# A change to a kernel

A Trainium2 kernel in raw Bass. Each change is traced through the code before it is run; then its result is given, and at the end why.

## The inputs

From the reference program:

~~~python
D_MODEL = 1024
BATCH = 1
SEQ = 1024
DEPTH = 1
D_MIX = D_MODEL
SB_HEAD_DIM = 64
D_SB = D_MIX // 2
SB_HEADS = D_SB // SB_HEAD_DIM
BLOCK_Q = 128
D_LRU = D_MIX // 4
LRU_BLOCKS = 4
LRU_BLOCK = D_LRU // LRU_BLOCKS
LRU_CONV_WIDTH = 4
LRU_C = 8.0
D_CONF = D_MIX // 4
CONF_CONV_WIDTH = 31
D_IN = 3 * D_SB + 2 * D_LRU + 2 * D_CONF
N_GROUPS = 4
EXPERTS_PER_GROUP = 8
N_EXPERTS = N_GROUPS * EXPERTS_PER_GROUP
TOP_K_FINE = 2
D_EXPERT = D_MODEL // 2
MOE_BLOCK = 256
EPS = 1e-6
DEPTH_2 = 2
GRID_W = 64
CTX_LEN = 256
DEEPNORM_ALPHA = (2 * DEPTH_2) ** 0.25
DEEPNORM_BETA = (8 * DEPTH_2) ** -0.25
LN_EPS = 1e-6
N_EVEN = (DEPTH_2 + 1) // 2
N_ODD = DEPTH_2 // 2
GLA_HEADS = 4
GLA_DK = 64
GLA_DV = 128
GLA_QK_W = GLA_HEADS * GLA_DK
GLA_V_W = GLA_HEADS * GLA_DV
GLA_GATE_RANK = 16
GLA_TAU = 16.0
GLA_CHUNK = 64
MLA_HEADS = 8
MLA_NOPE = 64
MLA_ROPE = 32
MLA_V = 64
MLA_Q_RANK = 256
MLA_KV_RANK = 128
MLA_V_W = MLA_HEADS * MLA_V
MLA_SCALE = (MLA_NOPE + MLA_ROPE) ** -0.5
def setup_inputs(seed=0):
    out = dict(first_inputs(seed))
    for name, value in second_inputs(seed + 1).items():
        if name != "x":
            out[name + "_2"] = value
    return out
def setup_inputs(seed=0):
    import zlib
    import numpy as np
    out = dict(_drawn_inputs(seed))
    spreads = {}
    factors = {'k_norm_g': 2.785,
     'lru_ba': 8.0,
     'lru_bx': 6.201,
     'conf_ln_b': 4.255,
     'conf_pw_b': 2.903,
     'ctx_2': 8.0,
     'c_ctx_2': 4.153,
     'ada_b_2': 5.148,
     'gla_b_2': 8.0,
     'gla_norm_g_2': 8.0,
     'mla_q_norm_g_2': 8.0,
     'mla_w_uq_2': 6.905,
     'mla_kv_norm_g_2': 8.0,
     'sgu_b_2': 4.841}
    for name, (base, spread) in spreads.items():
        noise = np.random.default_rng([zlib.crc32(name.encode()), seed]).standard_normal(out[name].shape)
        drawn = base * np.exp(spread * noise) if base else spread * noise
        out[name] = jnp.asarray(drawn.astype(out[name].dtype))
    for name, factor in factors.items():
        out[name] = (out[name] * factor).astype(out[name].dtype)
    return out
~~~

## The kernel

This version passes the check below. Parts that the changes do not touch are left out, as marked.

~~~python
from contextlib import ExitStack
import concourse.bass as bass
from concourse import mybir
F32 = mybir.dt.float32
F32R = mybir.dt.float32r
I32 = mybir.dt.int32
U32 = mybir.dt.uint32
ALU = mybir.AluOpType
ACT = mybir.ActivationFunctionType
AX = mybir.AxisListType.X
ADD, SUB, MUL, MAX, MIN = ALU.add, ALU.subtract, ALU.mult, ALU.max, ALU.min
EPS = 1e-6
# ... lines 13 to 16 left out
    def up(self, *key):
        self.n += self.step
        assert not Signal.settled or self.count[key] == self.n, (self.sem, key)
        self.count[key] = self.n
        return self.sem, self.step
    def at(self, *key):
        return self.sem, self.count[key] if Signal.settled else self.count.get(key, 0)
# ... lines 24 to 26 left out
    def up(self, *key):
        return self.base.up(self.stage, *key)
    def at(self, *key):
        return self.base.at(self.stage, *key)
# ... lines 31 to 42 left out
    def wait_ge(self, sem, value):
        if value > self.had.get(id(sem), 0):
            self.had[id(sem)] = value
            self.e.wait_ge(sem, value)
# ... lines 47 to 49 left out
class Ring:
    def __init__(self, banks):
        self.banks, self.bank, self.before, self.empty = banks, {}, {}, {}
        self.start()
    def start(self):
        self.at, self.held = {}, {}
    def take(self, key, order):
        n = self.at.get(order, 0)
        self.at[order] = n + 1
        return self.take_bank(key, order[n % len(order)])
    def take_bank(self, key, b):
        self.bank[key] = b
        self.before[key] = self.held.get(b)
        self.held[b] = key
        return self.banks[b]
    def ps(self, *key):
        return self.banks[self.bank[key]]
# ... lines 67 to 72 left out
        self.hi, self.lo = hi, lo
T = 1024
NT = 8
# ... lines 76 to 118 left out
def build(nc, A, out):
    constants_at = {}
    at = 0
# ... lines 122 to 128 left out
    with ctx:
        MEM = ctx.enter_context(nc.sbuf_tensor("mem", [128, 401 * K4 // 2], F32))
        mem_at = nc.sbuf_base - 401 * K4 * 2
        CS = ctx.enter_context(nc.sbuf_tensor("cst", [128, NC - 256], F32))
        SM = ctx.enter_context(nc.sbuf_tensor("small", [128, 534], F32))
        PSM = ctx.enter_context(nc.psum_tensor("psm", [128, 8, 512], F32))
        PB = Ring([PSM[:, i, :] for i in range(8)])
# ... lines 136 to 142 left out
        def mem(kb, shape, p=128):
            n = 1
            for s in shape:
                n *= s
            o = round(kb * K4)
            ap = MEM[0:p, o:o + n]
            if len(shape) == 2:
                ap = ap.rearrange("p (a b) -> p a b", a=shape[0])
            if len(shape) == 3:
                ap = ap.rearrange("p (a b c) -> p a b c", a=shape[0], b=shape[1])
            return ap
        rounds = {}
        def rounded(kb, n):
            if (kb, n) not in rounds:
                rounds[kb, n] = nc.alloc_sbuf_tensor_at(f"r{len(rounds)}", [128, n], F32R,
                                                        offset=mem_at + round(kb * 1024))[:, :]
            return rounds[kb, n]
        def cst(name):
            o, n = constants_at[name]
            return CS[:, o:o + n]
# ... lines 163 to 168 left out
        def mm(p, o, l, r, start, stop):
            return p.e.matmul(o, l, r, start=start, stop=stop, skip_group_check=True)
        def mm3(p, o, l, r, c, ls, rs, first, last):
            mm(p, o, l.hi[c][:, ls], r.hi[c][:, rs], first, False)
            mm(p, o, l.hi[c][:, ls], r.lo[c][:, rs], False, False)
            return mm(p, o, l.lo[c][:, ls], r.hi[c][:, rs], False, last)
        ALL = (0, 1, 2, 3, 4, 5, 6, 7)
        def take(p, *key, order=ALL):
            ps = PB.take(key, order)
            for count in PB.emptied(*key):
                p.wait_ge(*count)
            return ps
        def take_bank(p, b, *key):
            ps = PB.take_bank(key, b)
            for count in PB.emptied(*key):
                p.wait_ge(*count)
            return ps
# ... lines 186 to 191 left out
        LN_EXP = "natural_log_exp_and_others"
# ... lines 193 to 197 left out
        TB = 184.5
        xs = A["x"][0].rearrange("(t p) d -> p t d", p=128)
        class Pieces:
# ... lines 201 to 210 left out
            def rows(self, kb, srcs, R, n):
                w = R // 2 * n
                hi, lo = [], []
# ... lines 214 to 242 left out
            def split_scalar(self, p, i):
# ... lines 244 to 246 left out
                for q in range(2):
                    h, _ = self.halves(kb, w, q)
                    p.e.activation(h, mem(self.raw(i), [R * n])[:, w * q:w * q + w], ACT.Copy).then_inc(*self.hi_done.up(i, q))
# ... lines 250 to 259 left out
        def piece(kb, src, col, n=256):
# ... lines 261 to 283 left out
        class Turned:
# ... lines 285 to 309 left out
                    p.then(p.e.tensor_tensor(sq8[:, a:b], mvv[:, a:b, 0], mvv[:, a:b, 0], MUL), self.dve, "sq", q)
# ... lines 311 to 357 left out
            def split_scalar(self, p, half=None, cs=range(8)):
                for q, c, m in self.blocks(half, cs):
# ... lines 360 to 371 left out
                    o.then_inc(*self.act.up("hi", q, c))
# ... lines 373 to 376 left out
            def split_vector(self, p, half=None, cs=range(8)):
                p.wait_ge(*self.dve.at("norm", self.part(half)[-1] // 2 * 2 + 1 if self.n > 1 else 0))
                for q, c, m in self.blocks(half, cs):
# ... lines 380 to 383 left out
                    p.wait_ge(*self.act.at("hi", q, c))
# ... lines 385 to 388 left out
                    o.then_inc(*self.dve.up("lo", q, c))
# ... lines 390 to 396 left out
        ctv = ct.rearrange("p (j r) -> p j r", j=2)
# ... lines 398 to 402 left out
        CDB, CLG, CLB, CPB, LCW, LCB, LBA, LBX, LAM, ONG = 31, 32, 33, 34, 35, 39, 40, 41, 42, 43
# ... lines 404 to 479 left out
        lru_pe, lru_act, lru_dve = sig("lru_pe"), sig("lru_act"), sig("lru_dve")
        conf_pe, conf_act, conf_dve, pw_in = sig("conf_pe"), sig("conf_act"), sig("conf_dve"), load("pw_in")
# ... lines 482 to 484 left out
        def run(steps, n=1):
            for _ in range(n):
                next(steps, None)
# ... lines 488 to 535 left out
        def qk_tail_tensor(p, k):
            ps = take(p, "qs", k, order=SB_)
            p.wait_ge(*in_act.at("sq", k))
            mm(p, ps[:, :], cst("bd64"), sqb[k % 4], True, True).then_inc(*in_pe.up("qs", k))
        SPLIT_AT = {1: 5, 5: 6, 9: 7, 14: 9, 15: 8}
        def project_scalar(p, lru, conf):
# ... lines 542 to 564 left out
            for k, (e, half) in enumerate(QKT):
# ... lines 566 to 568 left out
                p.e.activation(sqb[k % 4], PB.ps("qk", k), ACT.Square).then_inc(*in_act.up("sq", k))
# ... lines 570 to 578 left out
            for i in range(NT):
# ... lines 580 to 582 left out
                p.wait_ge(*lru_dve.at("y", 1))
                p.wait_ge(*lru_pe.at("g", 1, 1, 1))
                p.e.activation(VH[i], PB.ps("v", i), ACT.Copy).then_inc(*in_act.up("v", i))
# ... lines 586 to 592 left out
        def project_vector(p, lru, conf):
# ... lines 594 to 619 left out
            for k, (e, half) in enumerate(QKT):
                if k >= 2:
                    qk_tail_vector(p, k - 2)
                for _ in range(2):
                    run(conf)
# ... lines 625 to 629 left out
            for i in range(NT):
                p.wait_ge(*in_act.at("v", i))
                p.wait_ge(*in_pe.at("qk", 15))
                p.e.tensor_tensor(VL[i], PB.ps("v", i), VH[i].bitcast(F32), SUB).then_inc(*in_dve.up("v", i))
                PB.frees(("v", i), in_dve.at("v", i))
                run(conf, 4)
# ... lines 636 to 644 left out
        LA, LI, LTM = mem(W2 + 8, [1024]), mem(W2 + 12, [1024]), mem(TB + 14, [512])
        def lru_tensor(p):
            yield
            yield
            for j in range(2):
                p.wait_ge(*gates_in.at(1, 3))
                for half in range(2):
                    for g in range(2):
                        ps = take(p, "lg", j, half, g, order=GB_)
                        p.wait_ge(*lru_dve.at("x", j))
# ... lines 655 to 659 left out
        def lru_scalar(p):
            p.wait_ge(*pro_dve.at("ct"))
            p.then(p.e.activation(lt1, ctv[:, :, LAM], ACT.Abs), lru_act, "abs")
# ... lines 663 to 666 left out
            for j in range(2):
                LT = XRP[:, j, 0:1024]
                for half in range(2):
                    for g, (dst, b) in enumerate(((LA, LBA), (LI, LBX))):
                        p.wait_ge(*lru_pe.at("g", j, half, g))
                        if j:
                            p.wait_ge(*lru_dve.at("y", 0))
# ... lines 674 to 678 left out
                p.wait_ge(*lru_dve.at("la"))
                p.wait_ge(*lru_dve.at("x", 1))
                p.then(p.e.activation(LT, LA, ACT.Tanh, scale=la8n[:, j:j + 1]), lru_act, "tanh", j)
                p.e.preload_act_table_set(LN_EXP)
                p.e.activation(LA, LA, ACT.Exp, scale=la8[:, j:j + 1]).then_inc(*lru_act.up("a", j))
                yield
                for half in range(2):
                    t = LT[:, 512 * half:512 * half + 512]
                    if half or j:
                        p.wait_ge(*lru_dve.at("one", *((j, 0) if half else (0, 1))))
# ... lines 689 to 692 left out
                p.wait_ge(*lru_dve.at("one", j, 1))
# ... lines 694 to 696 left out
        def lru_vector(p):
            p.wait_ge(*pro_dve.at("ct"))
            p.then(p.e.tensor_scalar(lt2, ctv[:, :, LAM], -1.0, 0.0, MUL, MAX), lru_dve, "neg")
            p.wait_ge(*lru_act.at("sp"))
            p.then(p.e.tensor_tensor(lt1, lt1, lt2, ADD), lru_dve, "sp")
            p.e.tensor_scalar(la8n, lt1, 8.0, None, MUL).then_inc(*lru_dve.up("lan"))
            p.e.tensor_scalar(la8, lt1, -8.0, None, MUL).then_inc(*lru_dve.up("la"))
            p.wait_ge(*pro_pool.at("xr"))
            for j in range(2):
                p.wait_ge(*in_dve.at("xr", 1, 1))
                p.then(p.e.tensor_scalar(LX[j], XRP[:, j, 3:1027], tap(j, LCW + 3), tap(j, LCB), MUL, ADD), lru_dve, "c3", j)
                for i in range(3):
                    o = p.e.scalar_tensor_tensor(LX[j], XRP[:, j, i:i + 1024], tap(j, LCW + i), LX[j], MUL, ADD)
                    if i < 2:
                        p.then(o, lru_dve, "c", j, i)
                o.then_inc(*lru_dve.up("x", j))
                yield
            for j in range(2):
# ... lines 715 to 717 left out
                for half in range(2):
                    s0 = slice(512 * half, 512 * half + 512)
                    p.wait_ge(*lru_act.at("2t", j, half))
                    p.e.tensor_tensor(LT[:, s0], LT[:, s0], LTM, SUB).then_inc(*lru_dve.up("one", j, half))
# ... lines 722 to 724 left out
                p.then(p.e.tensor_tensor(LT, LT, LI, MUL), lru_dve, "ui", j)
                p.then(p.e.tensor_tensor(LT, LT, LX[j], MUL), lru_dve, "u", j)
                yield
                p.wait_ge(*lru_act.at("a", j))
                p.then(p.e.tensor_tensor_scan(LI, LA, LT, 0.0, MUL, ADD), lru_dve, "h", j)
                p.wait_ge(*in_act.at("xg", 1, 1))
                p.e.tensor_tensor(YB[:, j, :], LI, XG[:, j, :], MUL).then_inc(*lru_dve.up("y", j))
# ... lines 732 to 736 left out
        def conf_tensor(p):
            for _ in range(62):
                yield
            for half in range(2):
                s0 = slice(512 * half, 512 * half + 512)
                cb = take(p, "cm", half, order=AZ)
                p.wait_ge(*conf_dve.at("conv", 1))
                mm(p, cb[:, :], cst("ones"), CA[:, 0, s0], True, False)
                mm(p, cb[:, :], cst("ones"), CA[:, 1, s0], False, True).then_inc(*conf_pe.up("mean", half))
# ... lines 746 to 749 left out
                p.wait_ge(*conf_act.at("sq", half, 1))
                mm(p, cb[:, :], cst("ones"), CQ[:, 0, :], True, False)
                mm(p, cb[:, :], cst("ones"), CQ[:, 1, :], False, True).then_inc(*conf_pe.up("var", half))
# ... lines 753 to 764 left out
        def conf_scalar(p):
            for _ in range(62):
                yield
            for half in range(2):
                s0 = slice(512 * half, 512 * half + 512)
                yield
                yield
                for j in range(2):
# ... lines 773 to 775 left out
                    p.e.activation(CQ[:, j, :], CA[:, j, s0], ACT.Square).then_inc(*conf_act.up("sq", half, j))
# ... lines 777 to 779 left out
                rsqrt(p, CR, PB.ps("cs", half), 256, conf_act, "r", half).then_inc(*conf_act.up("r", half))
                PB.frees(("cs", half), conf_act.at("ln", "r", half))
                yield
                for j in range(2):
                    yield
                    p.wait_ge(*conf_dve.at("ln", half, j))
                    p.e.activation(CQ[:, j, :], CA[:, j, s0], ACT.Sigmoid).then_inc(*conf_act.up("e", half, j))
                    yield
                    yield
                for j in range(2):
                    yield
                    p.wait_ge(*conf_pe.at("pw", half, j))
                    p.e.activation(YC[:, j, s0], PB.ps("cw", half, j), ACT.Identity, bias=tap(j, CPB)
                                   ).then_inc(*conf_act.up("y", half, j))
                    PB.frees(("cw", half, j), conf_act.at("y", half, j))
                    yield
        def conf_vector(p):
# ... lines 797 to 809 left out
            for half in range(2):
                s0 = slice(512 * half, 512 * half + 512)
# ... lines 812 to 821 left out
                for j in range(2):
                    p.wait_ge(*conf_act.at("r", half))
# ... lines 824 to 828 left out
                    p.wait_ge(*conf_act.at("e", half, j))
# ... lines 830 to 836 left out
        YT = mem(32, [8, T])
        KP = [mem(8 * i, [2, 1024]) for i in range(3)]
        RT = [mem(48 + 16 * i, [8, 2, 256]) for i in range(2)]
        DV, DVD = mem(96, [NT, 512]), mem(TB, [NT, 512])
        STEP = rounded(162, 384)
        ITEMS = [(hp, qt) for hp in range(4) for qt in range(8)]
        N_AT = len(ITEMS)
        CHUNK = [(s, c) for s, (hp, qt) in enumerate(ITEMS) for c in range(1 + qt // 4)]
        TURNS = [(s, b) for s, (hp, qt) in enumerate(ITEMS) for b in range(1 + qt // 2)]
        at_pe, at_act, at_dve, at_pool = sig("at_pe"), sig("at_act"), sig("at_dve"), sig("at_pool")
# ... lines 847 to 865 stand in the diff
            for i in range(NT + 1):
                if i < NT:
                    ps = take_bank(p, i % 4, "dv", i)
                    p.wait_ge(*in_dve.at("v", i))
                    mm(p, ps[:, :], STEP[:, 0:128], VH[i], True, False)
                    last = mm(p, ps[:, :], STEP[:, 0:128], VL[i], False, i == 0)
                    if i:
                        mm(p, ps[:, :], STEP[:, 128:256], VH[i - 1], False, False)
                        last = mm(p, ps[:, :], STEP[:, 128:256], VL[i - 1], False, True)
                    last.then_inc(*at_pe.up("dv", i))
                if i:
# ... lines 877 to 879 left out
                    mm(p, ps[:, :], STEP[:, 256:384], VL[i - 1], False, True).then_inc(*at_pe.up("last", i - 1))
        def attention_tensor(p, conf):
            steps_tensor(p)
            for s in range(N_AT + 3):
                if s < N_AT:
                    keys_tensor(p, s)
                run(conf)
                if 0 <= s - 2 < N_AT:
                    turn_left_tensor(p, s - 2)
# ... lines 889 to 894 stand in the diff
            for c in range(1 + qt // 4):
                k, w = CHUNK.index((s, c)), min(512, n - 512 * c)
                if s == 0:
                    p.wait_ge(*in_dve.at("qk", 15))
                pss = [take_bank(p, 2 * (k % 2) + h, "z", k, h) for h in range(2)]
                for h in range(2):
                    q0 = 64 * h
                    last = mm(p, pss[h][:, 0:w], QK[q0:q0 + 64, hp, 128 * qt:128 * qt + 128],
                              QK[q0:q0 + 64, 4 + hp, 512 * c:512 * c + w], True, True)
                last.then_inc(*at_pe.up("z", k))
        def turn_left_tensor(p, s):
            hp, qt = ITEMS[s]
            p.wait_ge(*at_dve.at("left", s, 1))
            for b in range(1 + qt // 2):
                ps = take_bank(p, 4 + TURNS.index((s, b)) % 2, "t", s, b)
# ... lines 910 to 913 left out
                last.then_inc(*at_pe.up("t", s, b))
        def turned_left(s, b):
            return at_act.at("rt", s, b)
        def weighted_tensor(p, s):
# ... lines 918 to 923 left out
            p.wait_ge(*at_dve.at("dvd", 7))
            ps = take_bank(p, 6, "pv", G)
# ... lines 926 to 932 left out
            last.then_inc(*at_pe.up("pv", G))
        def turn_left_copy(p, s):
            hp, qt = ITEMS[s]
            G = s // 2
            for b in range(1 + qt // 2):
                nk = min(2, qt + 1 - 2 * b)
                p.wait_ge(*at_pe.at("t", s, b))
                if G >= 2:
                    p.wait_ge(*at_pe.at("pv", G - 2))
                elif G == 0:
                    p.wait_ge(*in_pe.at("v", 7))
                else:
                    p.wait_ge(*at_pe.at("last", 7))
                p.e.activation(RT[G % 2][:, 2 * b:2 * b + nk, :, 128 * (qt % 2):128 * (qt % 2) + 128],
                               PB.ps("t", s, b)[:, 0:256 * nk].rearrange("p (a h q) -> p a h q", a=nk, h=2), ACT.Copy
                               ).then_inc(*at_act.up("rt", s, b))
                PB.frees(("t", s, b), at_act.at("rt", s, b))
        def attention_scalar(p, conf):
            p.wait_ge(*lru_dve.at("y", 1))
            p.e.activation(STEP[:, 0:256], cst("step"), ACT.Copy)
            p.e.activation(STEP[:, 256:383], cst("step")[:, 129:256], ACT.Copy)
            p.e.activation(STEP[:, 383:384], cst("ident")[:, 127:128], ACT.Copy).then_inc(*at_act.up("step"))
            for i in range(NT):
                p.wait_ge(*at_pe.at("dv", i))
                p.wait_ge(*in_pe.at("v", 7))
                p.e.activation(DV[:, i, :], PB.ps("dv", i), ACT.Copy).then_inc(*at_act.up("dv", i))
            for s in range(N_AT + 3):
                if s < N_AT:
                    keep_scalar(p, s)
                run(conf)
                if 0 <= s - 2 < N_AT:
                    turn_left_copy(p, s - 2)
# ... lines 965 to 972 stand in the diff
            for c in range(1 + qt // 4):
                k, w = CHUNK.index((s, c)), min(512, n - 512 * c)
                p.wait_ge(*at_pe.at("z", k))
                if s >= 3:
                    p.wait_ge(*at_pe.at("t", s - 3, ITEMS[s - 3][1] // 2))
                p.e.activation(KP[s % 3][:, :, 512 * c:512 * c + w], PSM[:, 2 * (k % 2):2 * (k % 2) + 2, 0:w], ACT.Sigmoid, scale=-1.0
                               ).then_inc(*at_act.up("keep", k))
# ... lines 980 to 986 stand in the diff
            p.e.activation(WH[j], WO[j], ACT.Copy).then_inc(*wo_act.up(j))
        def split_wo_vector(p, j):
            p.wait_ge(*wo_act.at(j))
            p.wait_ge(*wo_in[j // 4].at(4 * (j // 4) + 3))
            p.e.tensor_tensor(WL[j], WO[j], WH[j].bitcast(F32), SUB).then_inc(*wo_dve.up(j))
        def attention_vector(p, conf):
            p.e.memset(zero, 0.0).then_inc(*at_dve.up("zero"))
            for i in range(NT):
                p.wait_ge(*at_pe.at("last", i))
                p.e.tensor_copy(DVD[:, i, :], PB.ps("dv", i)).then_inc(*at_dve.up("dvd", i))
                PB.frees(("dv", i), at_dve.at("dvd", i))
            p.wait_ge(*at_dve.at("zero"))
            for s in range(N_AT + 3):
                run(conf)
# ... lines 1001 to 1011 stand in the diff
            p.wait_ge(*at_act.at("keep", CHUNK.index((s, qt // 4))))
            p.wait_ge(*at_pool.at("keep", s))
            for h in range(2):
                keep = KP[s % 3][:, h, 0:n][:, ::-1]
                p.e.tensor_tensor_scan(keep, keep, zero.broadcast_to([128, n]), 1.0, MUL, ADD).then_inc(*at_dve.up("left", s, h))
        def weighted_vector(p, s):
            hp, qt = ITEMS[s]
            g, G = qt // 2, s // 2
            p.wait_ge(*at_pe.at("pv", G))
            p.e.tensor_copy(YT[:, hp, 256 * g:256 * g + 256], PB.ps("pv", G)[:, 0:256]).then_inc(*at_dve.up("y", G))
            PB.frees(("pv", G), at_dve.at("y", G))
        def attention_pool(p):
            conf_pool(p)
            for s in range(N_AT):
                hp, qt = ITEMS[s]
                v = KP[s % 3][:, :, 128 * qt:128 * qt + 128]
# ... lines 1028 to 1035 stand in the diff
        GROUPS = ((4, 6), (6, 8), (0, 4))
# ... lines 1037 to 1105 stand in the diff
                    s_ = slice(512 * q, 512 * q + 512)
                    p.wait_ge(*wo_pe.at(i, q))
# ... lines 1108 to 1114 stand in the diff
        cnd = small(16)
        SCP = mem(192.5, [8, 32])
        BIA = mem(62, [512], p=12)
        ARW = [mem(kb, [512]) for kb in (32, 51.5, 53.5)]
        ADA_AT = [(144, 152), (184.5, 104), (64, 72), (80, 88), (160, 168), (112, 120), (184.5, 176), (64, 72), (80, 88), (160, 168), (112, 120),
                  (184.5, 176)]
        cond_in, bias_in, ada_out = load("cond_in"), load("ada_bias_in"), load("ada_out")
        ada_pe, ada_act, ada_pool_ = sig("ada_pe"), sig("ada_act"), sig("ada_pool")
        def ada_pool(p):
            p.e.dma_start(cnd[:, 0:8], A["c_2"][0].rearrange("(p c) -> p c", c=8)).then_inc(*cond_in.up("c"))
            p.e.dma_start(cnd[:, 8:16], A["c_ctx_2"].rearrange("(p c) -> p c", c=8)).then_inc(*cond_in.up("all"))
            p.wait_ge(*on_pe.at("sum", 1, 2))
# ... lines 1127 to 1149 left out
        def ada_sync(p):
            p.wait_ge(*on_dve.at("y", 1, 3))
            ada_fetch(p, 0)
            p.wait_ge(*on_pe.at("sum", 1, 2))
# ... lines 1154 to 1158 left out
        def ada_tensor(p, i0, i1):
            for i in range(i0, i1):
                g, k = i // 4, i % 4
                ps = take_bank(p, 5 + g, "ada", g) if k == 0 else PB.ps("ada", g)
# ... lines 1163 to 1174 left out
        def ada_rows(p, g):
            p.wait_ge(*ada_pe.at(4 * g + 3))
            p.then(p.e.activation(ARW[g], PB.ps("ada", g), ACT.Copy), ada_act, "rows", g)
# ... lines 1178 to 1191 left out
        def norm2_sync(p):
            p.wait_ge(*wo_pe.at(7, 1))
# ... lines 1194 to 1196 left out
        def norm2_vector(p):
            p.wait_ge(*n2_dve.at("mv", 7))
            p.then(p.e.tensor_tensor(sq8, mvv[:, :, 0], mvv[:, :, 0], MUL), n2_dve, "sq")
# ... lines 1200 to 1212 left out
        def norm2_scalar(p):
            ada_silu(p)
            p.e.preload_act_table_set(LN_EXP)
            p.wait_ge(*n2_dve.at("ms"))
            rsqrt(p, rs8, sq8, 1, n2_act, "rs").then_inc(*n2_act.up("rs"))
            for q in range(2):
# ... lines 1219 to 1222 left out
                for c in range(0, 8, 2):
                    p.wait_ge(*n2_pe.at("t", q, c))
                    p.e.activation(H2T[:, c, 512 * q:512 * q + 512], PB.ps("h2", q, c), ACT.Copy).then_inc(*n2_act.up("t", q, c))
                    PB.frees(("h2", q, c), n2_act.at("t", q, c))
            p.wait_ge(*n2_pe.at("logits"))
            p.e.activation(LT[0:36, :], PB.ps("logits")[0:36, :], ACT.Copy)
            p.e.activation(LT[64:100, :], PB.ps("logits")[64:100, :], ACT.Copy).then_inc(*n2_act.up("logits"))
            PB.frees(("logits",), n2_act.at("logits"))
        def norm2_tensor(p):
# ... lines 1232 to 1248 left out
            for i in range(NT):
# ... lines 1250 to 1283 left out
        def onehot(p, o, i, v, n, iota, idx, *key):
            p.then(p.e.tensor_tensor(o, i, bcast(v, n), ALU.is_equal), rt_dve, "eq", *key)
            p.then(p.e.tensor_scalar(o, o, -64.0, 64.0, MUL, ADD), rt_dve, "far", *key)
            p.then(p.e.tensor_tensor(o, o, iota, ADD), rt_dve, "at", *key)
            p.then(p.e.tensor_reduce(idx, o, AX, MIN), rt_dve, "first", *key)
            p.then(p.e.tensor_tensor(o, iota, bcast(idx, n), ALU.is_equal), rt_dve, "hot", *key)
        def whole(p, o, i, n, *key):
            p.then(p.e.tensor_scalar(o, i, 1.0 / n, -0.5 * (n - 1) / n, MUL, ADD), rt_dve, "middle", *key)
            p.then(p.e.tensor_scalar(o, o, 12582912.0, None, ADD), rt_dve, "rounded", *key)
            p.then(p.e.tensor_scalar(o, o, 12582912.0, None, SUB), rt_dve, "whole", *key)
        def router_vector(p):
# ... lines 1295 to 1302 left out
            e.tensor_tensor(ec, LC, bcast(mc, 4), SUB).then_inc(*rt_dve.up("ec"))
# ... lines 1304 to 1318 left out
            e.tensor_tensor(e2, m2, m1, SUB).then_inc(*rt_dve.up("d2"))
# ... lines 1320 to 1335 left out
            p.then(e.memset(ON, 1.0), rt_dve, "on")
# ... lines 1337 to 1385 left out
        def router_tensor(p):
# ... lines 1387 to 1390 left out
            mm(p, ps[:, 0:256], cst("ones"), PR.rearrange("p a b -> p (a b)"), False, True).then_inc(*rt_pe.up("pos"))
            ps = take(p, "tot", order=FEW)
            p.wait_ge(*rt_dve.at("tot"))
            mm(p, ps[:, 0:32], cst("ones"), TOT, True, True).then_inc(*rt_pe.up("tot"))
# ... lines 1395 to 1426 left out
        XH = [[rounded(o + 2 * q, 512) for q in range(4)] for o in (40, 176)]
# ... lines 1428 to 1433 left out
        def experts_sync(p):
            first = {0: [n2_pe.at("t", 1, 7), h2_rest_out.at(7)], 1: [ada_pe.at(7)], 2: [ada_pe.at(8)],
# ... lines 1436 to 1493 left out
        def product_tensor(p, n, v, middle):
            hi, lo = cols(XH[n % 2][0:2], 4), cols(XH[n % 2][2:4], 4)
# ... lines 1496 to 1555 left out
        def turn_scalar(p, n):
            for q in range(2):
# ... lines 1558 to 1560 left out
                p.e.activation(XH[n % 2][q], PB.ps("x", n, q), ACT.Copy).then_inc(*moe_act.up("x", n, q))
# ... lines 1562 to 1572 left out
        def turn_hidden_scalar(p, n):
# ... lines 1574 to 1576 left out
            p.e.activation(HH[n % 2][0], PB.ps("h", n), ACT.Copy).then_inc(*moe_act.up("h", n))
        def down_scalar(p, n):
# ... lines 1579 to 1581 left out
            for o in range(2):
                p.wait_ge(*moe_pe.at("y", n, 1, o))
                p.e.activation(YBE[k][:, 512 * o:512 * o + 512], PB.ps("y", n, o), ACT.Copy).then_inc(*moe_act.up("y", n, o))
# ... lines 1585 to 1599 left out
        def turn_vector(p, n):
            for q in range(2):
# ... lines 1602 to 1605 left out
                p.e.tensor_tensor(l, PB.ps("x", n, q), XH[n % 2][q].bitcast(F32), SUB).then_inc(*moe_dve.up("x", n, q))
# ... lines 1607 to 1623 left out
        def turn_hidden_vector(p, n):
# ... lines 1625 to 1628 left out
            p.e.tensor_tensor(l, PB.ps("h", n), h.bitcast(F32), SUB).then_inc(*moe_dve.up("h", n))
# ... lines 1630 to 1713 left out
        def overflow_scalar(p):
            for b in range(NOV):
# ... lines 1716 to 1723 left out
                p.e.activation(HTB[k], banks[4].rearrange("p (a b) -> p a b", a=4), ACT.Copy).then_inc(*ov_act.up("h", b))
# ... lines 1725 to 1727 left out
                p.e.activation(YBE[k][:, 512:1024], banks[6], ACT.Copy).then_inc(*ov_act.up("y", b))
# ... lines 1729 to 1876 left out
        def values_out(p, i):
# ... lines 1878 to 1880 left out
            else:
                p.e.activation(GV[:, i, :], PB.ps("gv", i), ACT.Copy).then_inc(*ev_act.up("gv", i))
# ... lines 1883 to 1929 left out
        def values_by_chunks(p, tiles_, w, nrm, group, order, then=None):
            for n_, c in enumerate(order):
# ... lines 1932 to 1935 left out
                p.wait_ge(*nrm.dve.at("lo", group, c))
# ... lines 1937 to 1998 left out
        def latents_tensor(p):
            for t, (src, gain, nj, o, n, k) in enumerate(LATENTS):
                yield
                ps = take(p, "lat", t)
                for j in range(nj):
                    p.wait_ge(*ln_act.at("sq", k + j))
# ... lines 2005 to 2007 left out
        def latents_scalar(p):
# ... lines 2009 to 2015 left out
            for t, (src, gain, nj, o, n, k) in enumerate(LATENTS):
                for j in range(nj):
                    if t >= 3:
                        p.wait_ge(*ln_pe.at(t - 2))
                    p.e.activation(MSQ[(k + j) % 4][:, 0:n], src[:, j, o:o + n], ACT.Square).then_inc(*ln_act.up("sq", k + j))
# ... lines 2021 to 2112 left out
        def fill_scalar(p):
            for n in range(2 * len(FILLS) + 2):
                if n and n % 2 == 0:
# ... lines 2116 to 2128 left out
                    p.e.activation(dst, PB.ps(name, j, o), ACT.Copy).then_inc(*ev_act.up(name, j, o))
# ... lines 2130 to 2178 left out
        def rise_sub_vector(p, u, ch):
# ... lines 2180 to 2182 left out
            p.e.tensor_tensor(KD[:, o:o + n], KD[:, o:o + n], E1[:, o:o + n], SUB).then_inc(*gl_dve.up("g", u, ch))
        def own_sums_vector(p, u):
# ... lines 2185 to 2198 left out
            p.e.tensor_tensor(E1[:, 256:1280].rearrange("p (c s) -> p c s", c=16), BL, BL[:, :, mid:mid + 1].broadcast_to([128, 16, 64]),
                              SUB).then_inc(*gl_dve.up("e1", u))
# ... lines 2201 to 2206 left out
            p.e.tensor_tensor_scan(GB[:, 0:256][:, d], cst("ones")[:, 0:1].broadcast_to([128, 256]), KD[:, 0:256][:, d], 0.0, MUL, ADD
                                   ).then_inc(*gl_dve.up("gb", u, 0))
# ... lines 2209 to 2233 left out
        def differences_vector(p, u):
            k = u % 2
            end, ce = ((63, 255), (0, 0))[k]
# ... lines 2237 to 2241 left out
            p.e.tensor_tensor(KD[:, 0:256], GB[:, ce:ce + 1].broadcast_to([128, 256]), GB[:, 0:256], SUB).then_inc(*gl_dve.up("kd", u, 1))
# ... lines 2243 to 2401 left out
        def turns_scalar(p, u, qs):
            for q in qs:
# ... lines 2404 to 2407 left out
                p.e.activation(KDT[:, 4 * q:4 * q + m_, :], PB.ps("kt", u, q)[:, 0:128 * m_].rearrange("p (a b) -> p a b", a=m_),
                               ACT.Copy).then_inc(*gl_act.up("kdt", u, q))
# ... lines 2410 to 2445 left out
        def read_tensor(p, u, m):
# ... lines 2447 to 2451 left out
            for n_ in range(4):
# ... lines 2453 to 2457 left out
                for c in (2 * i, 2 * i + 1):
                    p.wait_ge(*gl_dve.at("s", u, order.index(c)))
# ... lines 2460 to 2463 left out
        def gla_norm_tensor(p, tau, heads):
            for n_ in heads:
                ps = take(p, "gn", tau, n_, order=PF if tau else PG)
                p.wait_ge(*gl_act.at("sq", tau, n_))
                mm(p, ps[:, :], cst("ones"), nbuf(tau, n_), True, True).then_inc(*gl_pe.up("sum", tau, n_))
        def squares_scalar(p, tau):
            for n_ in HEAD_HALF:
                p.wait_ge(*gl_pe.at("out", 2 * tau + 1, n_ % 2))
                p.e.activation(nbuf(tau, n_), PB.ps("o", tau, n_ // 2, n_ % 2), ACT.Square).then_inc(*gl_act.up("sq", tau, n_))
        def gla_norm_scalar(p, tau, heads):
            for n_ in heads:
                p.wait_ge(*gl_pe.at("sum", tau, n_))
# ... lines 2476 to 2484 left out
            p.e.tensor_copy(SS[:, state_order(k)[0], :], PB.ps("s0", u)[:, 0:128]).then_inc(*gl_dve.up("s", u, 0))
# ... lines 2486 to 2533 left out
        def gla_done(p):
            p.wait_ge(*gl_dve.at("y", 1, HEAD_HALF[3]))
            p.wait_ge(*gl_pe.at("sum", 1, HEAD_HALF[3]))
# ... lines 2537 to 2600 left out
        def up_scalar(p):
            gla_done(p)
            lk_there(p)
            p.e.activation(KT[64:96, 0, 0:256], LK[64:96, 0:256], ACT.Copy).then_inc(*up_act.up("kr"))
            for name, a, b in UP:
                if name == "kn":
                    for o, n in CHUNKS:
                        p.wait_ge(*up_pe.at("kn", a, o))
                        p.e.activation(KT[0:64, 2 * a + 1, o:o + n], PB.ps("kn", a, o)[64:128, 0:n], ACT.Copy).then_inc(*up_act.up("kn", a, o))
# ... lines 2610 to 2614 left out
                elif name == "qr":
# ... lines 2616 to 2619 left out
                    p.e.activation(RQ[k % 2], PB.ps("qr", k), ACT.Copy).then_inc(*up_act.up("qr", k))
                    PB.frees(("qr", k), up_act.at("qr", k))
                elif name == "rope":
                    k, s0 = ROPES.index((a, b)), slice(512 * b, 512 * b + 512)
                    p.wait_ge(*up_dve.at("qr", k))
                    for q in (1, 3):
                        p.e.activation(QT[64:96, 4 * a + q, s0], RQ[k % 2][32 * q:32 * q + 32, :], ACT.Copy).then_inc(*up_act.up("qt", k, q))
                else:
                    p.wait_ge(*up_pe.at("mv", a))
                    p.e.activation(MV[:, a, :], PB.ps("mv", a), ACT.Copy).then_inc(*up_act.up("mv", a))
# ... lines 2630 to 2688 left out
        STEPS = [(hp, half, i) for hp in range(4) for half in range(2) for i in range(10)]
# ... lines 2690 to 2696 left out
        def pair_there(p, hp):
            g = hp // 2
            for half in range(2):
                p.wait_ge(*up_act.at("qt", ROPES.index((g, half)), 3))
                p.wait_ge(*up_dve.at("qt", ROPES.index((g, half))))
# ... lines 2702 to 2714 left out
        def hi_scalar(p, hp, n):
# ... lines 2716 to 2720 left out
            if what == 0:
                p.e.activation(KHI[hp % 2][hd][0:96, :], KT[:, h, :], ACT.Copy).then_inc(*ml_act.up("k", h))
            else:
                p.e.activation(QHI[hp % 2][hd][0:96, :], QT[:, h, :], ACT.Copy).then_inc(*ml_act.up("q", h))
# ... lines 2725 to 2863 left out
            ps = PB.ps("pv", hp, half)
# ... lines 2865 to 2871 left out
        def sums_tensor(p, t):
# ... lines 2873 to 2875 left out
            ps = PB.ps("sum", hp, half)
            end = t == len(STEPS) - 1
# ... lines 2878 to 2901 left out
                    p.then(p.e.activation(RSUM, PB.ps("sum", hp, half), ACT.Ln), ml_act, "ln", hp, half)
# ... lines 2903 to 2915 left out
                    p.then(p.e.tensor_tensor(y, PB.ps("pv", hp, half), RSUM, MUL), ml_dve, "o", hp, half)
# ... lines 2917 to 3407 left out
        def tensor(e):
            p = On(e)
            p.wait_ge(*consts_in.at())
            conf = conf_tensor(p)
# ... lines 3412 to 3429 left out
        def scalar(e):
            p = On(e)
            norm1_scalar(p)
            conf = conf_scalar(p)
# ... lines 3434 to 3450 left out
        def vector(e):
            p = On(e)
            norm1_vector(p)
            conf = conf_vector(p)
# ... lines 3455 to 3515 left out
~~~

## The check

Each version is built for the chip and then run in the instruction-level simulator with its race detector on. The run must end, and the outputs must be finite and agree with the reference within bounds. A version can fail by a data race, a semaphore race, a deadlock, NaN or inf, wrong values, a read of memory that it has not written, or a refusal by the build. The simulator fills memory that was never written with NaN and refuses most reads of bytes that still belong to an earlier tile.

## Change 1, to the kernel above

~~~diff
--- before.py
+++ after.py
@@ -847,19 +847,19 @@
         zero = small(1)
         wo_in = [load("wo0_in"), load("wo1_in")]
         w_o = A["w_out"][0].rearrange("(j p) n -> p j n", p=128)
-        WO = [mem(kb, [1024]) for kb in (80, 84, 88, 92, 24, 28, 160, 164)]
-        WH = [rounded(kb, 1024) for kb in (112, 128, 116, 132, 120, 136, 124, 140)]
-        WL = [rounded(kb, 1024) for kb in (80, 84, 88, 92, 96, 100, 160, 164)]
-        WO_HI = {12: 0, 14: 1, 20: 2, 22: 3, 27: 4, 29: 5}
+        WO = [mem(kb, [1024]) for kb in (24, 28, 160, 164, 80, 84, 88, 92)]
+        WH = [rounded(kb, 1024) for kb in (120, 136, 124, 140, 112, 128, 116, 132)]
+        WL = [rounded(kb, 1024) for kb in (96, 100, 160, 164, 80, 84, 88, 92)]
+        WO_HI = {12: 4, 14: 5, 20: 6, 22: 7, 27: 0, 29: 1}
         wo_act, wo_dve, wo_pe = [Later(x, "wo") for x in (at_act, at_dve, at_pe)]
         def attention_sync(p):
             p.wait_ge(*at_pe.at("last", 7))
-            for j in range(8):
+            for j in (4, 5, 6, 7, 0, 1, 2, 3):
                 p.e.dma_start(WO[j], w_o[:, j, :]).then_inc(*wo_in[j // 4].up(j))
             p.wait_ge(*at_pe.at("t", N_AT - 1, 3))
             for i in range(NT):
                 if i == 6:
-                    p.wait_ge(*wo_dve.at(5))
+                    p.wait_ge(*wo_dve.at(1))
                 p.e.dma_start(X[:, i, :], xs[:, i, :]).then_inc(*x_in[i].up("again"))
         def steps_tensor(p):
             p.wait_ge(*at_act.at("step"))
@@ -889,6 +889,9 @@
                 run(conf)
                 if 0 <= s - 3 < N_AT and ITEMS[s - 3][1] % 2:
                     weighted_tensor(p, s - 3)
+                if s == N_AT:
+                    for t in range(2):
+                        out_sums_tensor(p, 0, t, take_bank(p, (7, 0)[t], "on", 0, t))
         def keys_tensor(p, s):
             hp, qt = ITEMS[s]
             n = 128 * qt + 128
@@ -965,8 +968,16 @@
                 run(conf)
                 if s in WO_HI:
                     split_wo_scalar(p, WO_HI[s])
-            run(conf, 100)
-            p.e.preload_act_table_set(LN_EXP)
+                if s == N_AT - 1:
+                    run(conf, 100)
+                    p.wait_ge(*lru_dve.at("y", 1))
+                    p.wait_ge(*conf_act.at("y", 1, 1))
+                    for t in range(2):
+                        out_squares_scalar(p, 0, t)
+                if s == N_AT:
+                    p.e.preload_act_table_set(LN_EXP)
+            for t in range(2):
+                out_rsqrt(p, 0, t)
         def keep_scalar(p, s):
             hp, qt = ITEMS[s]
             n = 128 * qt + 128
@@ -980,7 +991,7 @@
                 for h in range(2):
                     PB.frees(("z", k, h), at_act.at("keep", k))
         def wo_hi_free(p, j):
-            p.wait_ge(*at_pe.at("z", CHUNK.index((8 * (j // 2) + 7, 1))))
+            p.wait_ge(*at_pe.at("z", CHUNK.index((8 * ((j + 4) % 8 // 2) + 7, 1))))
         def split_wo_scalar(p, j):
             wo_hi_free(p, j)
             p.wait_ge(*wo_in[j // 4].at(4 * (j // 4) + 3))
@@ -1001,11 +1012,13 @@
                 if s < N_AT:
                     left_vector(p, s)
                 run(conf)
+                if s == N_AT + 2:
+                    run(conf, 100)
+                    out_rows_vector(p, 0, 0)
                 if 0 <= s - 3 < N_AT and ITEMS[s - 3][1] % 2:
                     weighted_vector(p, s - 3)
-                if s in WO_HI and WO_HI[s] < 4:
+                if s in WO_HI and WO_HI[s] >= 4:
                     split_wo_vector(p, WO_HI[s])
-            run(conf, 100)
         def left_vector(p, s):
             hp, qt = ITEMS[s]
             n = 128 * qt + 128
@@ -1028,8 +1041,8 @@
                 p.wait_ge(*at_act.at("keep", CHUNK.index((s, qt // 4))))
                 p.e.affine_select(out=v, in_=v, compare_op=ALU.is_gt, fill=1.0, base=0, pattern=[[0, 2], [-1, 128]], channel_multiplier=1
                                   ).then_inc(*at_pool.up("keep", s))
-        NSQ = [mem(TB + 2 * i, [512]) for i in range(8)]
-        NR = [mem(144 + 2 * i, [512]) for i in range(6)]
+        NSQ = [mem(kb, [512]) for kb in (TB, TB + 2, TB + 4, TB + 6, 144, 146, 148, 150)]
+        NR = [mem(kb, [512]) for kb in (152, 154, 156, 158, TB + 8, TB + 10)]
         YH = [rounded(48 + 4 * j, 1024) for j in range(8)]
         YL = [rounded(32 + 4 * j if j < 4 else 152.25 + 4 * j, 1024) for j in range(8)]
         Y2, WO2_ = Two(YH, YL), Two(WH, WL)
@@ -1037,69 +1050,98 @@
         on_pe, on_act, on_dve = sig("on_pe"), sig("on_act"), sig("on_dve")
         def yt(j):
             return YT[:, j, :] if j < 4 else YB[:, j - 4, :] if j < 6 else YC[:, j - 6, :]
-        def out_norm_tensor(p, half):
-            for t, (j0, j1) in enumerate(GROUPS):
-                ps = take(p, "on", half, t)
-                for j in range(j0, j1):
-                    p.wait_ge(*on_act.at("sq", half, j))
-                    last = mm(p, ps[:, :], cst("ones"), NSQ[j], j == j0, j == j1 - 1)
-                last.then_inc(*on_pe.up("sum", half, t))
-        def out_norm_scalar(p, half):
-            s0 = slice(512 * half, 512 * half + 512)
-            for t, (j0, j1) in enumerate(GROUPS):
-                if half == 0 and t == 0:
-                    p.wait_ge(*at_dve.at("y", N_AT // 2 - 1))
-                    p.wait_ge(*lru_dve.at("y", 1))
-                    p.wait_ge(*conf_act.at("y", 1, 1))
-                if half:
-                    p.wait_ge(*on_pe.at("sum", 0, t))
-                for j in range(j0, j1):
-                    p.e.activation(NSQ[j], yt(j)[:, s0], ACT.Square).then_inc(*on_act.up("sq", half, j))
-                if t:
-                    out_rsqrt(p, half, t - 1)
-            out_rsqrt(p, half, 2)
-            for t, (j0, j1) in enumerate(GROUPS):
-                for j in range(j0, j1):
-                    p.wait_ge(*on_dve.at("y", half, j))
-                    p.e.activation(YH[j][:, s0], yt(j)[:, s0], ACT.Copy).then_inc(*on_act.up("hi", half, j))
+        def out_sums_tensor(p, half, t, ps):
+            j0, j1 = GROUPS[t]
+            for j in range(j0, j1):
+                p.wait_ge(*on_act.at("sq", half, j))
+                last = mm(p, ps[:, :], cst("ones"), NSQ[j], j == j0, j == j1 - 1)
+            last.then_inc(*on_pe.up("sum", half, t))
+        def attention_read(p):
+            p.wait_ge(*at_pe.at("pv", N_AT // 2 - 1))
+        def out_squares_scalar(p, half, t):
+            j0, j1 = GROUPS[t]
+            if half:
+                p.wait_ge(*on_pe.at("sum", 0, t))
+            for j in range(j0, j1):
+                p.e.activation(NSQ[j], yt(j)[:, 512 * half:512 * half + 512], ACT.Square).then_inc(*on_act.up("sq", half, j))
+        def out_hi_scalar(p, half, t):
+            j0, j1 = GROUPS[t]
+            for j in range(j0, j1):
+                p.wait_ge(*on_dve.at("y", half, j))
+                p.e.activation(YH[j][:, 512 * half:512 * half + 512], yt(j)[:, 512 * half:512 * half + 512], ACT.Copy
+                               ).then_inc(*on_act.up("hi", half, j))
         def out_rsqrt(p, half, t):
             j0, j1 = GROUPS[t]
             p.wait_ge(*on_pe.at("sum", half, t))
             rsqrt(p, NR[3 * half + t], PB.ps("on", half, t), 128 * (j1 - j0), on_act, half, t).then_inc(*on_act.up("r", half, t))
             PB.frees(("on", half, t), on_act.at("ln", half, t))
-        def out_norm_vector(p, half):
+        def out_rows_vector(p, half, t):
+            j0, j1 = GROUPS[t]
+            p.wait_ge(*on_act.at("r", half, t))
+            for j in range(j0, j1):
+                y = yt(j)[:, 512 * half:512 * half + 512]
+                p.e.scalar_tensor_tensor(y, y, ctv[:, j % 2, ONG + j // 2:ONG + j // 2 + 1], NR[3 * half + t], MUL, MUL
+                                         ).then_inc(*on_dve.up("y", half, j))
+        def out_lo_vector(p, half, t):
             s0 = slice(512 * half, 512 * half + 512)
-            for t, (j0, j1) in enumerate(GROUPS):
-                p.wait_ge(*on_act.at("r", half, t))
-                for j in range(j0, j1):
-                    y = yt(j)[:, s0]
-                    p.e.scalar_tensor_tensor(y, y, ctv[:, j % 2, ONG + j // 2:ONG + j // 2 + 1], NR[3 * half + t], MUL, MUL
-                                             ).then_inc(*on_dve.up("y", half, j))
-            for t, (j0, j1) in enumerate(GROUPS):
-                for j in range(j0, j1):
-                    p.wait_ge(*on_act.at("hi", half, j))
-                    p.e.tensor_tensor(YL[j][:, s0], yt(j)[:, s0], YH[j][:, s0].bitcast(F32), SUB).then_inc(*on_dve.up("lo", half, j))
+            j0, j1 = GROUPS[t]
+            for j in range(j0, j1):
+                p.wait_ge(*on_act.at("hi", half, j))
+                p.e.tensor_tensor(YL[j][:, s0], yt(j)[:, s0], YH[j][:, s0].bitcast(F32), SUB).then_inc(*on_dve.up("lo", half, j))
+        def w_out_part(p, i, q, js, ps, first, end):
+            for j in js:
+                last = mm3(p, ps[:, :], Y2, WO2_, j, slice(128 * i, 128 * i + 128), slice(512 * q, 512 * q + 512),
+                           first and j == js[0], end and j == js[-1])
+            if end:
+                last.then_inc(*wo_pe.up(i, q))
         def w_out_tensor(p):
-            out_norm_tensor(p, 0)
+            own, mixed = (4, 5, 6, 7), (0, 1, 2, 3)
             p.wait_ge(*wo_dve.at(7))
-            for i in range(NT):
+            p.wait_ge(*on_dve.at("lo", 0, 7))
+            for i in range(3):
+                for q in range(2):
+                    w_out_part(p, i, q, own, take(p, "wo", i, q), True, False)
+                    if i == 0 and q == 0:
+                        out_sums_tensor(p, 0, 2, take(p, "on", 0, 2))
+            p.wait_ge(*wo_dve.at(3))
+            p.wait_ge(*on_dve.at("lo", 0, 3))
+            for i in range(3):
+                for q in range(2):
+                    w_out_part(p, i, q, mixed, PB.ps("wo", i, q), False, True)
+                if i == 0:
+                    for t in range(3):
+                        out_sums_tensor(p, 1, t, take(p, "on", 1, t))
+            for i in range(3, NT):
                 p.wait_ge(*on_dve.at("lo", i // 4, 3))
                 for q in range(2):
-                    ps = take(p, "wo", i, q)
-                    for j in range(8):
-                        last = mm3(p, ps[:, :], Y2, WO2_, j, slice(128 * i, 128 * i + 128), slice(512 * q, 512 * q + 512), j == 0, j == 7)
-                    last.then_inc(*wo_pe.up(i, q))
-                if i == 0:
-                    out_norm_tensor(p, 1)
+                    w_out_part(p, i, q, own + mixed, take(p, "wo", i, q), True, True)
         def w_out_scalar(p):
-            out_norm_scalar(p, 0)
-            for j in range(6, 8):
+            attention_read(p)
+            for t in range(2):
+                out_hi_scalar(p, 0, t)
+            p.wait_ge(*at_dve.at("y", N_AT // 2 - 1))
+            out_squares_scalar(p, 0, 2)
+            for j in (2, 3):
                 split_wo_scalar(p, j)
-            out_norm_scalar(p, 1)
+            out_rsqrt(p, 0, 2)
+            out_hi_scalar(p, 0, 2)
+            for t in range(3):
+                out_squares_scalar(p, 1, t)
+                if t:
+                    out_rsqrt(p, 1, t - 1)
+            out_rsqrt(p, 1, 2)
+            for t in range(3):
+                out_hi_scalar(p, 1, t)
         def w_out_vector(p):
-            out_norm_vector(p, 0)
-            for j in range(4, 8):
+            out_rows_vector(p, 0, 1)
+            for t in range(2):
+                out_lo_vector(p, 0, t)
+            for j in (0, 1):
                 split_wo_vector(p, j)
+            out_rows_vector(p, 0, 2)
+            for j in (2, 3):
+                split_wo_vector(p, j)
+            out_lo_vector(p, 0, 2)
             for i in range(NT):
                 p.wait_ge(*x_in[i].at("again"))
                 for q in range(2):
@@ -1108,7 +1150,10 @@
                     p.e.tensor_tensor(X[:, i, s_], PB.ps("wo", i, q), X[:, i, s_], ADD).then_inc(*wo_dve.up("x", i, q))
                     PB.frees(("wo", i, q), wo_dve.at("x", i, q))
                 if i == 0:
-                    out_norm_vector(p, 1)
+                    for t in range(3):
+                        out_rows_vector(p, 1, t)
+                    for t in range(3):
+                        out_lo_vector(p, 1, t)
                 p.wait_ge(*wo_dve.at("x", i, 1))
                 bn_row(p, n2_dve, i, X[:, i, :])
         ada_d = nc.dram_tensor("ada_d", [2, 2, 3072], F32).ap()
~~~

### Trace

1. The diff, hunk by hunk.
- WO/WH/WL/WO_HI: the same eight addresses per list, given to `j` rotated by four. The load order is 4..7, 0..3, and the gate for reloading X is `wo_dve.at(1)`.
- attention_tensor: at s=32, the sums of "on",0,0 and 0,1 in banks 7 and 0.
- attention_scalar: at s=31, conf is drained and groups 0 and 1 are squared. The table preload is at s=32, with two rsqrts after the loop.
- wo_hi_free: index `(j + 4) % 8 // 2`.
- attention_vector: at s=34, conf is drained and rows(0,0) run. The weight splits there are j>=4.
- NSQ: j=0..3 at 184.5..192.5, j=4..7 at 144..152. NR: 152, 154, 156, 158, 192.5, 194.5, each 2 KiB.
- Out norm is cut into helpers. w_out_tensor accumulates j=4..7 first for i<3, then j=0..3. The scalar and vector orders are new.
- Last hunk: rows(1,t) and then lo(1,t) after i=0.

2. Does the rotation keep each weight slot's guard? For j=4, WO is at 80 and WH at 112, with free index 0. For j=0, WO is at 24, WH at 120, and (4//2)=2. For j=3, WH is at 140 and (7//2)=3. These are the old pairs of address and index. `wo_in[1].at(7)` and `wo_in[0].at(3)` are each the last load on their semaphore. X tiles 6 and 7 were gated on the slots at 24 and 28, which are now j=0 and 1, so `wo_dve.at(1)` follows the renaming.

3. WL[0] and WL[1] lie at 96..104, inside DV (96..112). Could vector split them while PE still reads DV? `split_wo_vector` 0 and 1 come after `weighted_vector(p, 31)` on the same queue, which waits `at_pe.at("pv", 15)`. PE's last DV read is over by then.

4. Could the early conf drain hang? Scalar at s=31 has already issued keep(31) and turn_left_copy(29), and then waits on conf work. Vector can pass s=32, because pv 14 needs only rt(29) and PE issues it before the new sums. At s=33 it has no weighted step (30 has even qt), and at s=34 it drains conf before asking for pv 15. PE stops at s=32 in `out_sums_tensor` until `on_act.at("sq", 0, j)`, after two `run(conf)` per trip for 33 trips, 66 in all. The projection's vector code shows at least 32+32 runs against the 62 idle yields, so the 66 are likely enough for what is left of conf. Conf's exact yields on PE are left out; the printed lines show no cycle.

5. Next, rows(0,0) on vector wait for r(0,0). Scalar reaches `out_rsqrt(p, 0, 0)` after turn_left_copy(31), which needs t(31) and no later vector work. PE's turn_left(31) is at s=33, after the sums, whose squares are already issued. No circle forms.

6. Banks: the previous holder of bank 0 is z 46 (48 chunks, even k uses banks 0 and 1), freed at its keep; bank 7 goes through `PB.emptied`. In w_out_tensor the takes are wo00, on02, wo01, wo10, wo11, wo20, wo21: seven distinct banks of the ALL rotation. on(1,0) is the eighth, on(1,1) reuses wo00's bank and on(1,2) reuses on02's. wo00 is finished by the mixed part before that, and vector frees it at x(0,0) before it needs half 1. on02 is freed by scalar's ln. Each wo bank starts with `first` at j=4 and continues with start False. PSUM accumulation bits are per bank, so sums in other banks do not clear them.

7. Y operands: YH[4..7] at 64..80 overlay RT[1]. `attention_read` waits pv 15 before `out_hi_scalar`. YH[0..3] at 48..64 come later still. YL[0..3] rewrite YT in place, after "hi" for that same j. PE reads the own part after `on_dve.at("lo", 0, 7)` and the mixed part after `wo_dve.at(3)` and lo(0,3).

8. NSQ[0..3] at 184.5..192.5 overlay DVD. `out_squares_scalar(p, 0, 2)` follows `at_dve.at("y", 15)`, hence pv 15. NSQ[4..7] and NR[0] at 144..154 lie where old NR lay, and scalar has waited for lru y 1 and conf y 1,1. Other tenants of 156..160 are on lines left out.

9. Later users of the moved scratch: `ada_fetch(p, 0)` targets (144, 152). It waits `on_dve.at("y", 1, 3)`, the last rows of half 1, so NR[3] at 158 has been read and every half-1 sum is complete. Item 1 goes to (184.5, 104) after `on_pe.at("sum", 1, 2)`. Items look like two 8 KiB halves, so the first ends at 192.5, and NSQ[0..3] are dead by then.

10. `SCP = mem(192.5, [8, 32])` covers 192.5..193.5. Before the change NSQ[4] held 192.5..194.5, last read by sum(1,1), so the pool's wait `on_pe.at("sum", 1, 2)` released it. Now NR[4] = `mem(TB + 8, [512])` holds 192.5..194.5, and `3 * half + t` = 4 is the rsqrt result of half 1, group 1.

11. Does sum(1,2) order NR[4]? Scalar issues squares(1,2), then `out_rsqrt(p, 1, 1)`, which writes NR[4]; vector reads it in rows(1,1) after r(1,1). PE's sum(1,2) needs only `sq` 1,0..3, issued before that rsqrt. When it completes, scalar may still be writing NR[4] and vector may not have read it. The wait that would cover this is `on_dve.at("y", 1, 7)`, and `ada_pool` does not print it.

12. What does pool write after its wait? Those lines are left out. The printed evidence is this: both `cnd` loads come before the wait; there is a compute signal `ada_pool_`; SCP has 32 columns per chunk for only two condition vectors, so the rest needs filling; and the guarded bytes were exactly SCP's old overlay. BIA at 62 lies in YH[3], which PE still reads long after sum(1,2), so this wait cannot be meant for it. A pool fill of SCP is the reading that fits. The Trainium skill's overview says engines run in parallel and synchronize only through semaphores, so that fill and NR[4]'s write and read would be unordered.

13. The remaining operands are legal: ACT and DVE on SBUF or PSUM, and rounded tiles for the hi and lo parts. The X additions and bn rows keep their waits.

14. Ranking: slots, banks and waits of the new schedule close. The open place is NR[4] against SCP at 192.5, released by a semaphore that precedes NR[4]'s use. The forecast is a data race between pool's preparation of SCP and the half-1 rsqrt or rows; the doubt is the unseen pool line.

Verdict before the run: it fails with a data race (chance of passing: 34 in 100).

### Result

The version failed with a data race.

~~~text
RaceCondition: Single-core race (core 0)
WRITE(mem) without proper synchronization with prior op READ(mem) which is DVE instruction #325, but this WRITE is only synchronized with DVE instructions through #320.
Prior Instruction I-15853 : DVE TensorScalarPtr out=[dt.float32@mem_set+46656:[[51328, 128], [1, 512]]] in=[dt.float32@mem_set+46656:[[51328, 128], [1, 512]], dt.float32@small_set+168:[[534, 128], [1, 1]], dt.float32@mem_set+49280:[[51328, 128], [1, 512]]] op0=AluOpType.mult reverse0=False op1=AluOpType.mult reverse1=False apply_transpose=False is_tensor_scalar_addr=False is_scalar_tensor_tensor=True is_tensor_tensor_scan=False negate_second_output=False  update:S[on_dve]++1
Current Instruction I-19466 :  PL Memset wait:S[on_pe]>=6 out=[dt.float32@mem_set+49280:[[51328, 128], [1, 256]]] mode=Const constant=0  update:S[ada_pool]++1
~~~

## Trying a fix

Steps 10 to 12 found this. Offset 49280 is 192.5 KiB: DVE #325 reads `NR[4]` there; Pool's Memset clears SCP after `S[on_pe]>=6`, sum(1,2), covering DVE only through #320. `NR` needs addresses outside SCP; `NR[5]`, equally late, should leave old `NSQ` space too.

~~~diff
--- before.py
+++ after.py
@@ -1043,5 +1043,5 @@
                                   ).then_inc(*at_pool.up("keep", s))
         NSQ = [mem(kb, [512]) for kb in (TB, TB + 2, TB + 4, TB + 6, 144, 146, 148, 150)]
-        NR = [mem(kb, [512]) for kb in (152, 154, 156, 158, TB + 8, TB + 10)]
+        NR = [mem(kb, [512]) for kb in (152, 154, 156, 158, 152, 154)]
         YH = [rounded(48 + 4 * j, 1024) for j in range(8)]
         YL = [rounded(32 + 4 * j if j < 4 else 152.25 + 4 * j, 1024) for j in range(8)]
~~~

`NR[4]` and `NR[5]` now reuse `NR[0]` and `NR[1]`. Scalar waits for y(0,4) to y(0,7) in `out_hi_scalar` before any half-1 rsqrt, so their readers are done; `ada_fetch(p, 0)` waits for y(1,3), after every half-1 row. SCP then overlays only DVD, read by pv 15 before sum(1,2). No wait or space is added. The risk is a tenant of 144 to 160 on a left-out line, or a hidden later fault. Chance of passing: 85 in 100.

The patched version passed the check.

The run confirms that moving `NR[4]` and `NR[5]` closes the race; it does not test the two moves singly, and the patched version was not run on a chip. The message names only `NR[4]`; `NR[5]`, at 194.5 to 196.5, lay outside SCP, so its move was not needed for the reported race. The patch cures the fault and adds no wait; it gives up separate addresses for four `NR` entries. "`NR` needs addresses outside SCP" is too strong: a Pool wait on `y` 1,7 would order the Memset too, as step 11 says; that was not run. "SCP then overlays only DVD" guesses at left-out lines.

## Why change 1 failed

Before the change, 192.5 held `NSQ[4]`, whose last readers were the matmuls of `sum(1, 0)`. PE issues these ahead of `sum(1, 2)`, so the same Pool wait protected SCP. The deciding rule, that engines synchronize only through semaphores, is in the Trainium skill's architecture overview. A chip has the same unordered zeroing and could get wrong rows; not run.

The trace in hindsight. Steps 10 and 11 decided it. Step 10 is false in "last read by sum(1,1)": `GROUPS[0]` is (4, 6), so `NSQ[4]` was last read by `sum(1, 0)`; the protection stands. Step 6 is loose in "PSUM accumulation bits are per bank": the bits are kept per column and 32-partition quadrant, and a matmul that starts a sum clears those of its own bank in the quadrants it writes; its conclusion stands. Step 12 inferred the Pool fill, whose line is left out, and the message's Memset of 256 elements settles it. Step 4 left conf's yields on PE open and step 8 left other tenants of 156..160 open. The patched version, which differs only in `NR`, raised neither a deadlock nor a race there.

To carry over. When scratch buffers trade addresses, find the next tenant of each address and check that its first access is ordered after the last access of the new occupant; a wait on a matmul sum covers its squared inputs, not the rsqrt result computed from that sum.
